# Scheduling of the remaining gate products against the branch stage and its shared weight-staging slots

A Trainium2 kernel in Tile, reviewed for correctness before it was run.

## The reference

~~~python
import math
import jax, jax.numpy as jnp
from jax import lax
import numpy as np
D_MODEL = 1024
BATCH = 1
SEQ = 1024
DEPTH = 1
HEAD_DIM = 64
BLOCK_Q = 128
N_SB_HEADS = 4
DIL_PATTERNS = ((128, 1), (512, 4), (2048, 16))
N_DIL_GROUPS = len(DIL_PATTERNS)
N_DIL_HEADS = 4
N_FOX_HEADS = 4
N_DIFF_HEADS = 4
DIFF_QK_DIM = HEAD_DIM // 2
N_BRANCH = 4
BRANCH_WIDTH = 4 * HEAD_DIM
D_FF = 4 * D_MODEL
RMS_EPS = 1e-6
N_ALIBI = N_DIL_GROUPS * N_DIL_HEADS + N_DIFF_HEADS
SB_W = N_SB_HEADS * HEAD_DIM
DIL_W = N_DIL_GROUPS * N_DIL_HEADS * HEAD_DIM
FOX_W = N_FOX_HEADS * HEAD_DIM
DIFF_QK_W = N_DIFF_HEADS * 2 * DIFF_QK_DIM
DIFF_V_W = N_DIFF_HEADS * HEAD_DIM
GATE_W = N_BRANCH * D_MODEL
SPLIT_SIZES = (SB_W,) * 3 + (DIL_W,) * 3 + (FOX_W,) * 3 + (N_FOX_HEADS,) + (DIFF_QK_W, DIFF_QK_W, DIFF_V_W) + (GATE_W,)
D_IN = sum(SPLIT_SIZES)
SPLIT_OFFSETS = tuple(sum(SPLIT_SIZES[:i + 1]) for i in range(len(SPLIT_SIZES) - 1))
kernel_name = 'hybrid_gated_four_mixer_decoder'
def rms_norm(x, g):
    xf = x.astype(jnp.float32)
    y = xf * lax.rsqrt(jnp.mean(xf * xf, axis=-1, keepdims=True) + RMS_EPS)
    return (y * g.astype(jnp.float32)).astype(x.dtype)
def alibi_slopes():
    return jnp.asarray(2.0 ** (-8.0 * np.arange(1, N_ALIBI + 1) / N_ALIBI), dtype=jnp.float32)
def _stick_breaking(q_blk, k, v, dist):
    z = jnp.einsum('bqhd,bshd->bhqs', q_blk, k).astype(jnp.float32) * (HEAD_DIM ** -0.5)
    strict = dist > 0
    log_keep = jnp.where(strict, jax.nn.log_sigmoid(-z), 0.0)
    log_between = lax.cumsum(log_keep, axis=3, reverse=True) - log_keep
    a = jnp.where(strict, jnp.exp(jax.nn.log_sigmoid(z) + log_between), 0.0)
    return jnp.einsum('bhqs,bshd->bqhd', a.astype(v.dtype), v)
def _dilated(q_blk, k, v, t_idx, slopes):
    outs, lses = [], []
    for g, (window, dil) in enumerate(DIL_PATTERNS):
        dists = dil * jnp.arange(window // dil + 1)
        idx = t_idx[:, None] - dists[None, :]
        valid = idx >= 0
        idx = jnp.maximum(idx, 0)
        kg = jnp.take(k[:, :, g], idx, axis=1)
        vg = jnp.take(v[:, :, g], idx, axis=1)
        s = jnp.einsum('bqhd,bqnhd->bhqn', q_blk[:, :, g], kg).astype(jnp.float32) * (HEAD_DIM ** -0.5)
        s = s - slopes[g][:, None, None] * dists.astype(jnp.float32)
        s = jnp.where(valid, s, -jnp.inf)
        lse = jax.nn.logsumexp(s, axis=-1)
        p = jnp.exp(s - lse[..., None])
        outs.append(jnp.einsum('bhqn,bqnhd->bqhd', p.astype(v.dtype), vg))
        lses.append(lse)
    alpha = jax.nn.softmax(jnp.stack(lses, axis=0), axis=0)
    alpha = jnp.transpose(alpha, (0, 1, 3, 2))[..., None]
    return jnp.sum(alpha.astype(v.dtype) * jnp.stack(outs, axis=0), axis=0)
def _forgetting(q_blk, k, v, cum_blk, cum, dist):
    s = jnp.einsum('bqhd,bshd->bhqs', q_blk, k).astype(jnp.float32) * (HEAD_DIM ** -0.5)
    s = s + jnp.transpose(cum_blk, (0, 2, 1))[..., None] - jnp.transpose(cum, (0, 2, 1))[:, :, None, :]
    p = jax.nn.softmax(jnp.where(dist >= 0, s, -jnp.inf), axis=-1)
    return jnp.einsum('bhqs,bshd->bqhd', p.astype(v.dtype), v)
def _differential(q_blk, k, v, dist, slopes, lam):
    s = jnp.einsum('bqhcd,bshcd->bchqs', q_blk, k).astype(jnp.float32) * (DIFF_QK_DIM ** -0.5)
    s = s - slopes[:, None, None] * dist.astype(jnp.float32)
    p = jax.nn.softmax(jnp.where(dist >= 0, s, -jnp.inf), axis=-1)
    w = p[:, 0] - lam * p[:, 1]
    return jnp.einsum('bhqs,bshd->bqhd', w.astype(v.dtype), v)
def _token_mixers(h, w_in, b_forget, lam, diff_g, diff_out_scale, slopes_dil, slopes_diff):
    bsz, seq, _ = h.shape
    proj = h @ w_in
    (qa, ka, va, qb, kb, vb, qc, kc, vc, f_logit, qd, kd, vd, gate_logit) = jnp.split(proj, SPLIT_OFFSETS, axis=-1)
    qa, ka, va = (a.reshape(bsz, seq, N_SB_HEADS, HEAD_DIM) for a in (qa, ka, va))
    qb, kb, vb = (a.reshape(bsz, seq, N_DIL_GROUPS, N_DIL_HEADS, HEAD_DIM) for a in (qb, kb, vb))
    qc, kc, vc = (a.reshape(bsz, seq, N_FOX_HEADS, HEAD_DIM) for a in (qc, kc, vc))
    qd, kd = (a.reshape(bsz, seq, N_DIFF_HEADS, 2, DIFF_QK_DIM) for a in (qd, kd))
    vd = vd.reshape(bsz, seq, N_DIFF_HEADS, HEAD_DIM)
    log_f = jax.nn.log_sigmoid(f_logit.astype(jnp.float32) + b_forget.astype(jnp.float32))
    cum = jnp.cumsum(log_f, axis=1)
    s_idx = jnp.arange(seq)
    def block(q0):
        t_idx = q0 + jnp.arange(BLOCK_Q)
        dist = t_idx[:, None] - s_idx[None, :]
        sl = lambda a: lax.dynamic_slice_in_dim(a, q0, BLOCK_Q, axis=1)
        return (_stick_breaking(sl(qa), ka, va, dist),
                _dilated(sl(qb), kb, vb, t_idx, slopes_dil),
                _forgetting(sl(qc), kc, vc, sl(cum), cum, dist),
                _differential(sl(qd), kd, vd, dist, slopes_diff, lam))
    o_a, o_b, o_c, o_d = lax.map(block, jnp.arange(seq // BLOCK_Q) * BLOCK_Q)
    unblock = lambda o: jnp.moveaxis(o, 0, 1).reshape(bsz, seq, o.shape[3], o.shape[4])
    o_d = rms_norm(unblock(o_d), diff_g) * diff_out_scale
    ys = jnp.stack([unblock(o_a), unblock(o_b), unblock(o_c), o_d], axis=2)
    return ys.reshape(bsz, seq, N_BRANCH, BRANCH_WIDTH), gate_logit
def setup_inputs(seed: int = 0) -> dict:
    key = jax.random.key(seed)
    ks = jax.random.split(key, 16)
    nrm = lambda k, shape, scale: jax.random.normal(k, shape, jnp.float32) * scale
    return {
        'x': nrm(ks[0], (BATCH, SEQ, D_MODEL), 1.0),
        'mix_norm_g': 1.0 + nrm(ks[1], (DEPTH, D_MODEL), 0.05),
        'w_in': nrm(ks[2], (DEPTH, D_MODEL, D_IN), D_MODEL ** -0.5),
        'b_forget': jax.random.uniform(ks[3], (DEPTH, N_FOX_HEADS), jnp.float32, 1.0, 4.0),
        'lambda_q1': nrm(ks[4], (DEPTH, DIFF_QK_DIM), 0.1),
        'lambda_k1': nrm(ks[5], (DEPTH, DIFF_QK_DIM), 0.1),
        'lambda_q2': nrm(ks[6], (DEPTH, DIFF_QK_DIM), 0.1),
        'lambda_k2': nrm(ks[7], (DEPTH, DIFF_QK_DIM), 0.1),
        'diff_norm_g': 1.0 + nrm(ks[8], (DEPTH, HEAD_DIM), 0.05),
        'w_branch': nrm(ks[9], (DEPTH, N_BRANCH, BRANCH_WIDTH, D_MODEL), BRANCH_WIDTH ** -0.5),
        'w_out': nrm(ks[10], (DEPTH, D_MODEL, D_MODEL), D_MODEL ** -0.5),
        'mlp_norm_g': 1.0 + nrm(ks[11], (DEPTH, D_MODEL), 0.05),
        'w_up': nrm(ks[12], (DEPTH, D_MODEL, D_FF), D_MODEL ** -0.5),
        'w_down': nrm(ks[13], (DEPTH, D_FF, D_MODEL), D_FF ** -0.5),
        'final_norm_g': 1.0 + nrm(ks[14], (D_MODEL,), 0.05),
    }
def reference(x, mix_norm_g, w_in, b_forget, lambda_q1, lambda_k1, lambda_q2, lambda_k2, diff_norm_g, w_branch, w_out, mlp_norm_g, w_up, w_down, final_norm_g):
    bsz, seq, _ = x.shape
    slopes = alibi_slopes()
    n0, n1 = N_DIL_HEADS, N_DIL_HEADS + N_DIFF_HEADS
    slopes_dil = jnp.stack([slopes[:n0], slopes[n1:n1 + N_DIL_HEADS], slopes[n1 + N_DIL_HEADS:]], axis=0)
    slopes_diff = slopes[n0:n1]
    for l in range(DEPTH):
        lambda_init = 0.8 - 0.6 * math.exp(-0.3 * l)
        lam = (jnp.exp(jnp.sum(lambda_q1[l].astype(jnp.float32) * lambda_k1[l].astype(jnp.float32)))
               - jnp.exp(jnp.sum(lambda_q2[l].astype(jnp.float32) * lambda_k2[l].astype(jnp.float32))) + lambda_init)
        h = rms_norm(x, mix_norm_g[l])
        ys, gate_logit = _token_mixers(h, w_in[l], b_forget[l], lam, diff_norm_g[l], 1.0 - lambda_init, slopes_dil, slopes_diff)
        branch = jnp.einsum('bsnc,ncd->bsnd', ys, w_branch[l])
        gates = jax.nn.sigmoid(gate_logit.reshape(bsz, seq, N_BRANCH, D_MODEL))
        x = x + jnp.sum(gates * branch, axis=2) @ w_out[l]
        h = rms_norm(x, mlp_norm_g[l])
        x = x + jnp.square(jax.nn.relu(h @ w_up[l])) @ w_down[l]
    return rms_norm(x, final_norm_g)
_drawn_inputs = setup_inputs
def setup_inputs(seed=0):
    import zlib
    import numpy as np
    out = dict(_drawn_inputs(seed))
    spreads = {}
    factors = {'lambda_k1': 3.351, 'lambda_q2': 6.506, 'lambda_k2': 6.227, 'diff_norm_g': 2.957}
    for name, (base, spread) in spreads.items():
        noise = np.random.default_rng([zlib.crc32(name.encode()), seed]).standard_normal(out[name].shape)
        drawn = base * np.exp(spread * noise) if base else spread * noise
        out[name] = __import__('jax').numpy.asarray(drawn.astype(out[name].dtype))
    for name, factor in factors.items():
        out[name] = (out[name] * factor).astype(out[name].dtype)
    return out
~~~

## The kernel before

This version deadlocked:

~~~text
DeadlockException: Deadlock detected!
Tile wr_2332_10933 (needed by I-10936, InstDMACopy from kernel.py::103) is waiting for a slot of tag 'wr' of pool 'wp' (bufs=4); all of that tag's slots are held by wr_2318_10836, wr_2319_10837, wr_2320_10840, wr_2321_10841.
Tile go_2368_11099 (needed by I-11100, InstDMACopy from kernel.py::263) is waiting for a slot of tag 'go' of pool 'gate' (bufs=2); all of that tag's slots are held by go_2347_11003, go_2359_11054.
Tile gq_2367_11098 (needed by I-11101, InstDMACopy from kernel.py::265) is waiting for a slot of tag 'gq' of pool 'gate' (bufs=2); all of that tag's slots are held by gq_2346_11002, gq_2358_11053.
Tile sg_2397_11226 (needed by I-11227, InstDMACopy from kernel.py::978) is waiting for a slot of tag 'sg' of pool 'gate' (bufs=15); all of that tag's slots are held by sg_2322_10907, sg_2323_10910, sg_2335_10939, sg_2336_10942, sg_2342_10980, sg_2343_10983, sg_2354_11031, sg_2355_11034, sg_2363_11076, sg_2364_11079, sg_2375_11127, sg_2376_11130, sg_2384_11172, sg_2385_11175, sg_2396_11223.
Tile yh_2416_11327 (needed by I-11331, InstTensorCopy from kernel.py::970) is waiting for a slot of tag 'ysp' of pool 'gate' (bufs=6); all of that tag's slots are held by yh_2324_10913, yh_2328_10923, yh_2412_11317, yl_2325_10914, yl_2329_10924, yl_2413_11318.
[cut]
~~~

Parts that the change does not touch are left out, as marked.

~~~python
import math
from contextlib import ExitStack
from itertools import chain, cycle
import numpy as np
import concourse.bass as bass
import concourse.tile as tile
from concourse import mybir
from concourse.masks import make_identity
from concourse._compat import with_exitstack
F32 = mybir.dt.float32
F32R = mybir.dt.float32r
BF16 = mybir.dt.bfloat16
I32 = mybir.dt.int32
AF = mybir.ActivationFunctionType
ALU = mybir.AluOpType
AX = mybir.AxisListType
PSUM = bass.MemoryType.PSUM
DRAM = bass.MemoryType.DRAM
P = 128
T = 1024
H = 512
D = 1024
NT = T // P
NK = D // P
NH = NK // 2
DFF = 4096
EPS = 1e-6
BIG = 1e30
SB_Q, SB_K, SB_V = 0, 256, 512
DIL_Q, DIL_K, DIL_V = 768, 1536, 2304
FOX_Q, FOX_K, FOX_V = 3072, 3328, 3584
DIF_Q, DIF_K, DIF_V = 3844, 4100, 4356
GATE = 4612
SLOPES = [float(np.float32(2.0 ** (-8.0 * j / 16))) for j in range(1, 17)]
DIL_SLOPES = (SLOPES[0:4], SLOPES[8:12], SLOPES[12:16])
DIF_SLOPES = SLOPES[4:8]
DILATION = (1, 4, 8)
BEFORE = ("", "vp", "v", "p", "pp", "vaaaapppp")
AFTER = ("aaaa", "aa", "a", "a", "aa", "aa")
MID = ("", "pppp")
N_PROD = (0, 9, 9, 9, 9, 10, 9)
N_GATE = 8
NU_DIL = 6
EVAC_LEAD = 1000
W_AT = 2
NORM_AT = 2
ORDER_N = (3, 2, 0, 1)
NWR, NWH, NS, NPT, NQK = 4, 4, 5, 6, 12
LAM_INIT = 0.8 - 0.6 * math.exp(0.0)
# ... lines 50 to 70 left out
):
# ... lines 72 to 75 left out
    dram = ctx.enter_context(tc.tile_pool(name="dram", bufs=1, space=DRAM))
    const = ctx.enter_context(tc.tile_pool(name="const", bufs=1))
    wp = ctx.enter_context(tc.tile_pool(name="wp", bufs=1))
    small = ctx.enter_context(tc.tile_pool(name="small", bufs=1))
    ident = const.tile([P, P], F32, name="ident")
    make_identity(nc, ident)
    ident_b = const.tile([P, P], BF16, name="ident_b")
    nc.vector.tensor_copy(ident_b, ident)
    half_neg = const.tile([P, 1], F32, name="half_neg")
    nc.vector.memset(half_neg, -0.5)
    one_col = const.tile([P, 1], F32, name="one_col")
    nc.vector.memset(one_col, 1.0)
    zero_col = const.tile([P, 1], F32, name="zero_col")
    nc.vector.memset(zero_col, 0.0)
    eps_col = const.tile([P, 1], F32, name="eps_col")
# ... lines 91 to 95 left out
    def wpiece(src, shape, eng=None):
        n = int(np.prod(shape))
        raw = wp.tile([P, 520], F32, tag="wr", bufs=NWR, name=nm("wr"))[:, :n]
        hi = wp.tile([P, 520], F32R, tag="wh", bufs=NWH, name=nm("wh"))[:, :n]
        lo = wp.tile([P, 520], F32R, tag="wl", bufs=NWH, name=nm("wl"))[:, :n]
# ... lines 101 to 114 left out
    def wcols(w, off, n, eng=None):
        kk = 512 // n if n <= 256 else 2
        kk = max(1, kk)
        res = []
        for j in range(NK // kk):
            src = w[j * kk * P:(j + 1) * kk * P, off:off + n].rearrange("(k p) c -> p k c", p=P)
            hi, lo = wpiece(src, (kk, n), eng)
# ... lines 122 to 136 left out
    def rstd_of(ss, n):
        nc.vector.tensor_scalar(ss, ss, 1.0 / n, EPS, op0=ALU.mult, op1=ALU.add)
        rs = small.tile([P, 1], F32, tag="rs", bufs=4, name=nm("rs"))
# ... lines 140 to 142 left out
    def rms_rstd(xt, sq, n):
        ss = small.tile([P, 1], F32, tag="ss", bufs=4, name=nm("ss"))
        nc.scalar.activation(sq, xt, AF.Square, accum_out=ss)
        return rstd_of(ss, n)
    def norm_transpose(xt, rs, g_bc, t, xn, pspool, tag):
# ... lines 148 to 150 left out
        for b in range(2):
            ps = pspool.tile([P, 4, P], F32, tag=tag, name=nm("nt"))
# ... lines 153 to 157 left out
    ys_d = [[dram.tile([P, T], F32, name=f"ys_{n}_{p}") for p in range(2)] for n in range(4)]
    yd_d = [dram.tile([P, T], F32, name=f"yd_{p}") for p in range(2)]
    dil_d = [[dram.tile([P, T], F32, name=f"dil_{g}_{p}") for p in range(2)] for g in range(3)]
    st_d = [dram.tile([2, 4, T], F32, name=f"st_{g}") for g in range(3)]
    dw_d = dram.tile([3, 4, T], F32, name="dw")
    cum_d = dram.tile([4, T], F32, name="cum")
    hT_pool = tc.tile_pool(name="hT", bufs=1, side="right")
    hT_pool_c = ctx.enter_context(ExitStack())
    hTp = hT_pool_c.enter_context(hT_pool)
    hq = {(kh, th): [hTp.tile([P, NH, H], F32R, name=f"hT{s}_{kh}{th}") for s in "hl"]
# ... lines 168 to 170 left out
    t_d = {i: [dram.tile([P, NH, H], F32, name=f"{i}{s}_d") for s in "hl"] for i in ("t1", "t2", "t3", "t4")}
    GPAIRS = [(n, d) for n in ORDER_N for d in range(NK // 2)]
    gl_d = {(n, dm): dram.tile([P, T], F32, name=f"gl_{n}_{dm}") for n in ORDER_N for dm in range(NK)}
    gu_d = {p: dram.tile([P, H], F32, name=nm("gu")) for p in GPAIRS}
    ge_d = {p: dram.tile([P, H], F32, name=nm("ge")) for p in GPAIRS}
    QUARTERS = (("a11", 0, 0), ("a12", NH, 0), ("a22", NH, P), ("a21", 0, P))
# ... lines 177 to 185 left out
    def wsplit2(i):
        hi, lo = (wp.tile([P, 520], F32R, tag=s, bufs=NWH, name=nm(s))[:, :H] for s in ("wh", "wl"))
# ... lines 188 to 200 left out
    def wr_slot():
        return wp.tile([P, 520], F32, tag="wr", bufs=NWR, name=nm("wr"))[:, :H]
# ... lines 203 to 279 left out
    with ExitStack() as actx:
        ps_lin = actx.enter_context(tc.tile_pool(name="ps_lin", bufs=3, space=PSUM))
        ps_sc = actx.enter_context(tc.tile_pool(name="ps_sc", bufs=2, space=PSUM))
        ps_t = actx.enter_context(tc.tile_pool(name="ps_t", bufs=2, space=PSUM))
        ps_o = actx.enter_context(tc.tile_pool(name="ps_o", bufs=1, space=PSUM))
        ap_ = actx.enter_context(tc.tile_pool(name="att", bufs=1, reuse_waits="tile"))
        g_bc = ap_.tile([P, D], F32, tag="s", bufs=NS, name="g_bc")
        for t in range(NT):
            xt = ap_.tile([P, D], F32, tag="qk", bufs=NQK, name=nm("xt"))
# ... lines 289 to 293 left out
            xn = ap_.tile([P, D], F32, tag="s", bufs=NS, name=nm("xn"))
            norm_transpose(xt, None, g_bc, t, xn, ps_t, "t")
        mask_sb = const.tile([P, P], BF16, name="mask_sb")
        nc.gpsimd.memset(mask_sb, 0.0)
        nc.gpsimd.affine_select(mask_sb, mask_sb, pattern=[[-1, P]], base=-1, channel_multiplier=1,
                                compare_op=ALU.is_ge, fill=-BIG)
        mask_fox = const.tile([P, P], BF16, name="mask_fox")
        nc.gpsimd.memset(mask_fox, 0.0)
        nc.gpsimd.affine_select(mask_fox, mask_fox, pattern=[[-1, P]], base=0, channel_multiplier=1,
                                compare_op=ALU.is_ge, fill=BIG)
        ones_blk_f = wp.tile([P, P], F32, tag="wr", bufs=NWR, name="ones_blk_f")
        nc.vector.memset(ones_blk_f, 0.0)
        nc.vector.memset(ones_blk_f[0:64, 0:64], 1.0 / 64)
        nc.vector.memset(ones_blk_f[64:128, 64:128], 1.0 / 64)
        ones_blk = const.tile([P, P], F32R, name="ones_blk")
        nc.vector.tensor_copy(ones_blk, ones_blk_f)
        cmask = const.tile([32, 32], F32, name="cmask")
        nc.vector.memset(cmask, 1.0)
        nc.gpsimd.affine_select(cmask, cmask, pattern=[[1, 32]], base=-1, channel_multiplier=-1,
                                compare_op=ALU.is_ge, fill=0.0)
        cm3 = cmask.rearrange("p (h b) -> p h b", h=4)
        nc.gpsimd.affine_select(cm3, cm3, pattern=[[-8, 4], [0, 8]], base=0, channel_multiplier=1,
                                compare_op=ALU.is_ge, fill=0.0)
        lam_in = wp.tile([P, 520], F32, tag="wr", bufs=NWR, name="lam_in")[:, :128].rearrange("p (a b) -> p a b", a=4)
        for i, a in enumerate((lambda_q1, lambda_k1, lambda_q2, lambda_k2)):
            nc.sync.dma_start(lam_in[:, i], a[0:1, :].to_broadcast([P, 32]))
        lam_pr = const.tile([P, 2, 32], F32, name="lam_pr")
        nc.vector.tensor_mul(lam_pr[:, 0], lam_in[:, 0], lam_in[:, 1])
        nc.vector.tensor_mul(lam_pr[:, 1], lam_in[:, 2], lam_in[:, 3])
        lam_s = const.tile([P, 2], F32, name="lam_s")
        nc.vector.reduce_sum(lam_s, lam_pr, axis=AX.X)
        lam_e = const.tile([P, 2], F32, name="lam_e")
        nc.scalar.activation(lam_e, lam_s, AF.Exp)
        neg_lam = const.tile([P, 1], F32, name="neg_lam")
        nc.vector.tensor_sub(neg_lam, lam_e[:, 1:2], lam_e[:, 0:1])
        nc.vector.tensor_scalar_add(neg_lam, neg_lam, -float(np.float32(LAM_INIT)))
        dg_col = const.tile([P, 1], F32, name="dg_col")
# ... lines 331 to 333 left out
        bf_row = const.tile([P, 4], F32, name="bf_row")
        nc.sync.dma_start(bf_row, b_forget[0:1, :].to_broadcast([P, 4]))
        di = ap_.tile([P, T], I32, tag="s", bufs=NS, name="di")
        nc.gpsimd.iota(di, pattern=[[-1, T]], base=896, channel_multiplier=1)
        dist = ap_.tile([P, T], F32, tag="s", bufs=NS, name="dist")
        nc.vector.tensor_copy(dist, di)
        nc.gpsimd.affine_select(dist, dist, pattern=[[-1, T]], base=896, channel_multiplier=1,
                                compare_op=ALU.is_ge, fill=BIG)
        dist_w = ap_.tile([P, 256], F32, name="dist_w")
        nc.gpsimd.affine_select(dist_w, dist[:, 768:1024], pattern=[[1, 256]], base=0, channel_multiplier=-1,
                                compare_op=ALU.is_ge, fill=BIG)
        dist_c = ap_.tile([P, P], F32, name="dist_c")
        par = ap_.tile([P, P], I32, tag="ptile", bufs=NPT, name="par")
# ... lines 347 to 349 left out
        def qk_tile(n):
            return ap_.tile([P, T], F32R, tag="qk", bufs=NQK, name=nm(n))
# ... lines 352 to 359 left out
        def lin_T(off, evac):
            ws = w_next(off, P)
            for th in range(2):
                ps = ps_lin.tile([P, 512], F32, tag="lin", name=nm("lin"))
                mm3(ps, [(ws[k], hT(k, th * H, H)) for k in range(NK)])
                with tc.high_priority(offset=EVAC_LEAD):
                    evac(th, ps)
# ... lines 367 to 389 left out
        def proj_v(voff, fl=None, v_d=None):
            n = 260 if fl is not None else 256
            ws = w_next(voff, n)
            if v_d is not None:
                stage = ap_.tile([P, 2, 2, 4, P], F32R, tag="v", bufs=3, name=nm("vs"))
            else:
                vt = [ap_.tile([P, NT, 2, P], F32R, tag="v", bufs=3, name=nm("v")) for _ in range(2)]
            per = 1 if fl is not None else 2
            for b0 in range(0, NT, per):
                ps = ps_lin.tile([P, 512], F32, tag="lin", name=nm("linv"))
                for j in range(per):
                    pairs = [(hT(k, (b0 + j) * P, P), ws[k]) for k in range(NK)]
                    if fl is not None:
                        mm3(ps[:, :n], pairs)
# ... lines 404 to 423 left out
        qk_d = {(w, g, pr): dram.tile([P, T], F32, name=f"{w}d_{g}_{pr}")
                for w in "qk" for g in range(3) for pr in range(2)}
        v_d = [[dram.tile([T, 4 * 64], F32, name=f"vd_{g}_{p}") for p in range(2)] for g in range(3)]
        def ahead_proj(w, g, pr):
# ... lines 428 to 433 left out
            for th in range(2):
                ps = ps_lin.tile([P, 512], F32, tag="lin", name=nm("lin"))
                mm3(ps, [(ws[k], hT(k, th * H, H)) for k in range(NK)])
                pss.append(ps)
            w_prefetch()
            for th in range(2):
                o = wp.tile([P, 520], F32, tag="wr", bufs=NWR, name=nm("gs"))[:, :H]
# ... lines 441 to 449 left out
        def gate_first(p):
            ws = w_next(*w_cols("a", *p))
            ps = ps_lin.tile([P, 512], F32, tag="lin", name=nm("lg"))
            for k in range(NK):
                (ah, al), (bh, bl) = ws[k], hT(k, 0, H)
                nc.tensor.matmul(ps, ah, bh, start=k == 0, stop=False, skip_group_check=True)
                nc.tensor.matmul(ps, ah, bl, start=False, stop=False, skip_group_check=True)
                nc.tensor.matmul(ps, al, bh, start=False, stop=k == NK - 1, skip_group_check=True)
                if k % NH < NH - 1:
                    continue
                if k == NK - 1:
                    w_prefetch()
                o = wp.tile([P, 520], F32, tag="wr", bufs=NWR, name=nm("gs"))[:, :H]
# ... lines 463 to 499 left out
        def make_t():
            for k in range(NH):
# ... lines 502 to 510 left out
                for i, o in (("t1", x11), ("t2", x22), ("t3", x12), ("t4", x21)):
                    hi, lo = (ap_.tile([P, H], F32R, tag="ptile", bufs=NPT, name=nm("tsp")) for _ in range(2))
# ... lines 513 to 516 left out
        def s_tile(n):
            return ap_.tile([P, T + 8], F32, tag="s", bufs=NS, name=nm(n))
        def stat(n, w=1):
            return small.tile([P, w], F32, tag="st", bufs=24, name=nm(n))
# ... lines 521 to 523 left out
        def pv(o_ps, groups):
# ... lines 525 to 532 left out
            for bank in banks:
                n = sum(len(g[2]) for g in bank) * P
                ps = ps_t.tile([P, 512], F32, tag="t", name=nm("pt"))
# ... lines 536 to 540 left out
                hi = ap_.tile([P, 512], F32R, tag="ptile", bufs=NPT, name=nm("pth"))
                lo = ap_.tile([P, 512], F32R, tag="ptile", bufs=NPT, name=nm("ptl"))
# ... lines 543 to 552 left out
        def o_evac(o_ps, y, h, th, dil):
            tmp = ap_.tile([64, 512], F32, tag="ptile", bufs=NPT, name=nm("otmp"))
# ... lines 555 to 579 left out
        def y_tile():
            return ap_.tile([P, T], F32, tag="y", bufs=1, name=nm("y"))
        def attend_sb(pr, q, k, kl, vt):
            y = y_tile()
            for h in range(2):
                for th in range(2):
                    o_ps = ps_o.tile([P, 512], F32, tag="o", name=nm("o"))
                    for qt in (2 * th, 2 * th + 1):
                        rows = []
                        for i in (2 * qt, 2 * qt + 1):
# ... lines 590 to 593 left out
                            for c, n in ch:
                                ps = ps_sc.tile([P, 512], F32, tag="sc", name=nm("sc"))[:, :n]
# ... lines 596 to 610 left out
        def fox_cum(fl):
            n = 32
            f = fl.rearrange("p h b -> p (h b)")
            fx = ap_.tile([P, 512], F32, tag="ptile", bufs=NPT, name="fx")
# ... lines 615 to 624 left out
            ps = ps_t.tile([P, 512], F32, tag="t", name="cum_ps")
            nc.tensor.transpose(ps[:n, :P], t3, ident)
            ls = small.tile([n, P], F32, name="ls")
            nc.scalar.copy(ls, ps[:n, :P])
            cm = small.tile([n, P], F32, name="cm")
            nc.vector.tensor_tensor_scan(cm, one_col[:n].to_broadcast([n, P]), ls, 0.0, op0=ALU.mult, op1=ALU.add)
            nc.tensor.matmul(ps[:n, P:P + 1], cmask, cm[:, P - 1:P], start=True, stop=True, skip_group_check=True)
            off = small.tile([n, 1], F32, name="off")
# ... lines 633 to 636 left out
            cq = small.tile([P, 4, NT], F32, name="cq")
            nc.vector.tensor_scalar_mul(cq.rearrange("p h b -> p (h b)"), ps[:, 256:256 + n], -1.0)
            return cq
        def attend_fox(pr, q, k, kl, vt, cq):
            y = y_tile()
            for h in range(2):
                hh = 2 * pr + h
                row = ap_.tile([P, T], F32, tag="s", bufs=NS, name=nm("cr"))
                nc.sync.dma_start(row, cum_d[hh:hh + 1, :].to_broadcast([P, T]))
                for th in range(2):
                    o_ps = ps_o.tile([P, 512], F32, tag="o", name=nm("o"))
                    for qt in (2 * th, 2 * th + 1):
                        rows = []
                        for i in (2 * qt, 2 * qt + 1):
# ... lines 651 to 655 left out
                            for ci, (c, n) in enumerate(chunks(w)):
                                ps = ps_sc.tile([P, 512], F32, tag="sc", name=nm("sc"))[:, :n]
# ... lines 658 to 674 left out
        def proj_diff(pr):
            res = []
            for off, scale, pat in ((DIF_Q + pr * P, -(32 ** -0.5), (0, 1, 0, 1)), (DIF_K + pr * P, 1.0, (0, 0, 1, 1))):
                st_ = ap_.tile([P, 2, T], F32R, tag="v", bufs=3, name=nm("dst"))
# ... lines 679 to 693 left out
        def attend_diff(pr, qs, ks, vt):
            y = y_tile()
            for h in range(2):
                bias = ap_.tile([P, T], F32, tag="s", bufs=NS, name=nm("tb"))
                nc.vector.tensor_scalar_mul(bias, dist, DIF_SLOPES[2 * pr + h])
                for th in range(2):
                    o_ps = ps_o.tile([P, 512], F32, tag="o", name=nm("o"))
                    for qt in (2 * th, 2 * th + 1):
                        rows = []
                        for i in (2 * qt, 2 * qt + 1):
# ... lines 704 to 706 left out
                            for c2 in range(2):
# ... lines 708 to 710 left out
                                for ci, (c, n) in enumerate(chunks(w)):
                                    ps = ps_sc.tile([P, 512], F32, tag="sc", name=nm("sc"))[:, :n]
# ... lines 713 to 731 left out
        def diff_norm(pr, th):
# ... lines 733 to 735 left out
            sp = ap_.tile([P, T + 8], F32R, tag="s", bufs=NS, name=nm("sp"))
# ... lines 737 to 741 left out
            def later():
                ps = ps_t.tile([P, 512], F32, tag="t", name=nm("rms"))
# ... lines 744 to 756 left out
        def attend_dil(g, pr, ops, vt, mnl):
            dil = DILATION[g]
            y = y_tile()
            for h in range(2):
# ... lines 761 to 764 left out
                bias = ap_.tile([P, 256], F32, tag="dbias", bufs=2, name=nm("db"))[:, :wd]
                nc.vector.tensor_scalar_mul(bias, dist_c if g == 2 else dist_w, slope)
                for th in range(2):
                    o_ps = ps_o.tile([P, 512], F32, tag="o", name=nm("o"))
                    for qt in (2 * th, 2 * th + 1):
# ... lines 770 to 772 left out
                        for j in range(2):
# ... lines 774 to 780 left out
                            ps = ps_sc.tile([P, 512], F32, tag="sc", name=nm("sc"))[:, :n]
# ... lines 782 to 798 left out
        def dil_stats(g, mnl):
            ps = ps_t.tile([P, 512], F32, tag="t", name=nm("stp"))
            nc.tensor.transpose(ps[:64, :P], mnl.rearrange("p a h b -> p (a h b)"), ident)
            sb = small.tile([64, P], F32, tag="stt", bufs=2, name=nm("stt"))
# ... lines 803 to 811 left out
        def unit_fox(pr):
            if pr == 0:
                fl = small.tile([P, 4, NT], F32, name="fl")
# ... lines 815 to 828 left out
        def plan_ahead(kinds):
            plan.extend(w_cols(*next(todo[i])) for i in kinds)
        for i in range(len(units)):
            u, pr = divmod(i, 2)
# ... lines 833 to 853 left out
        vts = [ap_.tile([P, NT, 2, P], F32R, tag="v", bufs=3, name=nm("v"))]
        gw = ap_.tile([P, 4 * H], F32, tag="v", bufs=3, name="gw")
        vts.append(ap_.tile([P, NT, 2, P], F32R, tag="v", bufs=3, name=nm("v")))
        land = ap_.tile([P, T], F32, tag="qk", bufs=NQK, name="land")
        sets = [[qk_tile(n) for n in ("q", "k", "kl")] for _ in range(3)]
        go = [ap_.tile([P, T], F32, tag="qk", bufs=NQK, name=nm("go")) for _ in range(2)]
# ... lines 860 to 862 left out
        go_ = cycle([t[:, i * H:(i + 1) * H] for t in go for i in range(2)])
        slots = (lambda: next(gw_), wr_slot)
        def bank():
            return ps_lin.tile([P, 512], F32, tag="lin", name=nm("lg"))
# ... lines 867 to 880 left out
        load_t("t1", (1, 0))
        fill = chain(gate_middle(GPAIRS, slots, bank, lambda: next(go_), got),
                     gate_last(GPAIRS[:-N_GATE], slots[0], bank, lambda: next(go_)))
        def products(n):
            for _ in range(n):
                next(fill, None)
        products(N_PROD[0])
        mnls = []
        for i in range(NU_DIL):
            g, pr = divmod(i, 2)
            if pr == 0:
                mnls.append(small.tile([P, 2, 4, NT], F32, tag="mnl", bufs=2, name=nm("mnl")))
            def ops(h):
                head_next()
                return ready[2 * i + h]
            attend_dil(g, pr, ops, vts[i % 2], mnls[g])
            if pr == 1:
                dil_stats(g, mnls[g])
            products(N_PROD[i + 1])
            if NORM_AT < i <= NORM_AT + 4:
                norm()
            if NORM_AT <= i < NORM_AT + 4:
                norm = diff_norm(*divmod(i - NORM_AT, 2))
        products(1000)
        got = [load_last(p, wr_slot, wr_slot) for p in GPAIRS[-N_GATE:][:2]]
    psA = ctx.enter_context(tc.tile_pool(name="psA", bufs=4, space=PSUM, reuse_waits="tile"))
    psB = ctx.enter_context(tc.tile_pool(name="psB", bufs=4, space=PSUM, reuse_waits="tile"))
    m_ctx = ctx.enter_context(ExitStack())
    gm_c = ctx.enter_context(ExitStack())
    gm = gm_c.enter_context(tc.tile_pool(name="gm", bufs=1, reuse_waits="tile"))
    sums_x1 = [gm.tile([P, NK * 512], F32, name=f"mg_{th}") for th in range(2)]
    merged = [[s[:, dm * 512:(dm + 1) * 512] for s in sums_x1] for dm in range(NK)]
    with tc.tile_pool(name="gate", bufs=1, reuse_waits="tile") as gp:
        def load_y(n, p, th):
            yr = gp.tile([P, 512], F32, tag="yr", bufs=6, name=nm("yr"))
            nc.sync.dma_start(yr, ys_d[n][p][:, th * 512:(th + 1) * 512])
            return yr
        def dil_weights():
            raw, tok = (gp.tile([32, 6 * P], F32, name=n) for n in ("dwr", "dwt"))
            mns, ls = [], []
            for kind, lst in ((0, mns), (1, ls)):
                for g, dil in enumerate(DILATION):
                    c = slice((3 * kind + g) * P, (3 * kind + g + 1) * P)
                    if g == 0:
                        nc.sync.dma_start(raw[:, c], st_d[g][kind].rearrange("h (b p) -> (h b) p", p=P))
                        lst.append(raw[:, c])
                        continue
                    for h in range(4):
                        nc.sync.dma_start(raw[8 * h:8 * h + 8, c].rearrange("b (r n) -> b r n", r=dil),
                                          st_d[g][kind][h].rearrange("(r b n) -> b r n", r=dil, b=NT))
                    nc.vector.tensor_copy(tok[:, c].rearrange("p (n r) -> p r n", r=dil),
                                          raw[:, c].rearrange("p (r n) -> p r n", r=dil))
                    lst.append(tok[:, c])
            mall = tok[:, 0:P]
            nc.vector.tensor_tensor(mall, mns[0], mns[1], op=ALU.min)
            nc.vector.tensor_tensor(mall, mall, mns[2], op=ALU.min)
            for g in range(3):
                nc.vector.tensor_sub(mns[g], mns[g], mall)
                nc.scalar.activation(mns[g], mns[g], AF.Exp, scale=-1.0)
                nc.vector.tensor_mul(ls[g], ls[g], mns[g])
            nc.vector.tensor_add(ls[0], ls[0], ls[1])
            nc.vector.tensor_add(ls[0], ls[0], ls[2])
            nc.vector.reciprocal(ls[1], ls[0])
            for g in range(3):
                nc.vector.tensor_mul(mns[g], mns[g], ls[1])
                nc.scalar.dma_start(dw_d[g].rearrange("h (b p) -> (h b) p", p=P), mns[g])
        def dil_sum(p, th):
            sl = slice(th * 512, th * 512 + 512)
            acc = None
            for g in range(3):
                o, w = (gp.tile([P, 512], F32, tag="yr", bufs=6, name=nm("dow")) for _ in range(2))
                nc.sync.dma_start(o, dil_d[g][p][:, sl])
                for h in range(2):
                    nc.sync.dma_start(w[64 * h:64 * h + 64],
                                      dw_d[g, 2 * p + h:2 * p + h + 1, sl].to_broadcast([64, 512]))
                nc.vector.tensor_mul(o, o, w)
                if acc is None:
                    acc = o
                else:
                    nc.vector.tensor_add(acc, acc, o)
            return acc
        def split_y(n):
            ys = []
            for p in range(2):
                hi = gp.tile([P, T], F32R, tag="ysp", bufs=6, name=nm("yh"))
                lo = gp.tile([P, T], F32R, tag="ysp", bufs=6, name=nm("yl"))
                for th in range(2):
                    sl = slice(th * 512, th * 512 + 512)
                    yr = dil_sum(p, th) if n == 1 else load_y(n, p, th)
                    nc.scalar.copy(hi[:, sl], yr)
                    nc.vector.tensor_sub(lo[:, sl], yr, hi[:, sl].bitcast(F32))
                ys.append((hi, lo))
            return ys
        def gate(n, dm, ths):
            res = {}
            for th in ths:
                sg = gp.tile([P, 512], F32, tag="sg", bufs=15, name=nm("sg"))
                nc.sync.dma_start(sg, gl_d[n, dm][:, th * 512:th * 512 + 512])
                nc.scalar.activation(sg, sg, AF.Sigmoid)
                res[th] = sg
            return res
        def w_br(n, dm):
            dp = dm - dm % 2
            return wpiece(w_branch[n, :, dp * P:(dp + 2) * P].rearrange("(k p) c -> p k c", p=P), (2, 256))
        def branch(n, dm, th, w, ys, sg):
            sl = slice(th * 512, th * 512 + 512)
            pb = psB.tile([P, 512], F32, tag="b", name=nm("pb"))
            c = slice((dm % 2) * P, (dm % 2) * P + P)
            mm3(pb, [((w[0][:, k, c], w[1][:, k, c]), (ys[k][0][:, sl], ys[k][1][:, sl])) for k in range(2)])
            m = merged[dm][th]
            if n == ORDER_N[0]:
                nc.vector.tensor_mul(m, pb, sg)
                return
            nc.vector.tensor_mul(sg, pb, sg)
            add = (nc.vector, nc.gpsimd)[0 if n == ORDER_N[-1] else th].tensor_add
            if n != ORDER_N[-1]:
                add(m, m, sg)
            else:
                add(sg, m, sg)
                nc.scalar.copy(mh[th][:, dm], sg)
                nc.vector.tensor_sub(ml[th][:, dm], sg, mh[th][:, dm].bitcast(F32))
        dil_weights()
        seq = [(n, dm, (0, 1)) for n in ORDER_N[:-1] for dm in range(NK)]
        seq += [(ORDER_N[-1], dm, (0,)) for dm in range(NK)]
        fill = gate_last(GPAIRS[-N_GATE:], lambda: gp.tile([P, 512], F32, tag="gq", bufs=2, name=nm("gq")),
                         lambda: psA.tile([P, 512], F32, tag="a", name=nm("pg")),
                         lambda: gp.tile([P, 512], F32, tag="go", bufs=2, name=nm("go")), got)
        nxt = gate(*seq[0])
        for i, (n, dm, ths) in enumerate(seq):
            if i == NK:
                hT_pool_c.close()
                mp = m_ctx.enter_context(tc.tile_pool(name="mp", bufs=1, reuse_waits="tile", side="right"))
                m_ = {(s, th): mp.tile([P, NK, 512], F32R, name=f"m{s}_{th}")
                      for s, th in (("l", 1), ("h", 1), ("h", 0), ("l", 0))}
                mh, ml = ([m_[s, th] for th in range(2)] for s in "hl")
            if i % NK == 0:
                ys = split_y(n)
            if dm % 2 == 0:
                w = w_br(n, dm)
            sgs = nxt
            if i + 1 < len(seq):
                nxt = gate(*seq[i + 1])
            for th in ths:
                branch(n, dm, th, w, ys, sgs[th])
            if i < NK:
                next(fill, None)
        x1 = [sums_x1[b // 2][:, b % 2 * 2 * D:(b % 2 + 1) * 2 * D].rearrange("p (t d) -> p t d", t=2)
              for b in range(NT // 2)]
        ss4 = small.tile([P, NT, 4], F32, name="ss4")
        def load_x1(th):
            for b in (2 * th, 2 * th + 1):
                nc.sync.dma_start(x1[b], x[2 * b * P:2 * (b + 1) * P, :].rearrange("(t p) d -> p t d", p=P))
        def out_proj(b, c, ws):
            cs = slice(c * 256, c * 256 + 256)
            ps = psA.tile([P, 2, 256], F32, tag="a", name=nm("po"))
            for j in range(2):
                th, tk = divmod(2 * b + j, 4)
                ts_ = slice(tk * P, (tk + 1) * P)
                mm3(ps[:, j], [((mh[th][:, k, ts_], ml[th][:, k, ts_]), ws[k]) for k in range(NK)])
            nc.vector.tensor_add(x1[b][:, :, cs], x1[b][:, :, cs], ps)
            for j in range(2):
                sq = small.tile([P, 512], BF16, tag="sq", bufs=1, name=nm("sq"))[:, :256]
                nc.scalar.activation(sq, x1[b][:, j, cs], AF.Square, accum_out=ss4[:, 2 * b + j, c:c + 1])
        load_x1(0)
        left = list(range(NK))
        sgs = [gate(n, dm, (1,))[1] for dm in left]
        for c in range(3):
            for b in range(2):
                for dm in [left.pop(0) for _ in range(min(len(left), 1 if b else 2))]:
                    if dm % 2 == 0:
                        w = w_br(n, dm)
                    branch(n, dm, 1, w, ys, sgs[dm])
                if b == 0:
                    ws = wcols(w_out, c * 256, 256, nc.vector)
                out_proj(b, c, ws)
        assert not left
        load_x1(1)
    NPAIR = DFF // 256
    APART = 3
    PRODUCTS = (("a11", "b11"), ("s2", "t2"), ("a12", "b21"), ("s1", "t1"), ("s3", "t3"), ("s4", "b22"),
                ("a22", "t4"))
    x1_d = [dram.tile([P, D], F32, name=f"x1_{t}") for t in range(NT)]
    h2a_c = ctx.enter_context(ExitStack())
    h2a = h2a_c.enter_context(tc.tile_pool(name="h2a", bufs=1, reuse_waits="tile", side="right"))
    rw_c = ctx.enter_context(ExitStack())
    rwp = rw_c.enter_context(tc.tile_pool(name="rwp", bufs=1, reuse_waits="tile", side="right"))
    tb = {i: [h2a.tile([P, NH, H], F32R, name=f"{i}{s}") for s in "hl"] for i in ("b11", "b21", "b22")}
    for i, m in (("t2", mh[0]), ("t1", ml[0]), ("t3", mh[1]), ("t4", ml[1])):
        tb[i] = [m[:, 0:NH], m[:, NH:NK]]
    raw = [rwp.tile([P, 2, NH, P], F32, name=f"raw_{t}") for t in range(NH)]
    g2_bc = rwp.tile([P, D], F32, name="g2_bc")
    nc.sync.dma_start(g2_bc, mlp_norm_g[0:1, :].to_broadcast([P, D]))
    def split(o, i):
        nc.scalar.copy(o[0], i)
        nc.vector.tensor_sub(o[1], i, o[0].bitcast(F32))
    def part(i, t):
        return [o[:, :, t * P:(t + 1) * P] for o in tb[i]]
    def norm2(t):
        xt = x1[t // 2][:, t % 2]
        nc.scalar.dma_start(x1_d[t], xt)
        ss = small.tile([P, 1], F32, tag="ss", bufs=4, name=nm("ss"))
        nc.vector.reduce_sum(ss, ss4[:, t], axis=AX.X)
        rs = rstd_of(ss, D)
        xn = rwp.tile([P, D], F32, tag="xn", bufs=1, name=nm("xn"))
        nc.vector.scalar_tensor_tensor(xn, xt, rs, g2_bc, op0=ALU.mult, op1=ALU.mult)
        pss = []
        for b in range(2):
            ps = psB.tile([P, NH, P], F32, tag="b", name=nm("nt"))
            for i in range(NH):
                nc.tensor.transpose(ps[:, i], xn[:, (NH * b + i) * P:(NH * b + i + 1) * P], ident)
            pss.append(ps)
            if t < NH:
                split(part(("b11", "b21")[b], t), ps)
                nc.scalar.copy(raw[t][:, b], ps)
        if t >= NH:
            b12, b22 = pss
            t -= NH
            b11, b21 = raw[t][:, 0], raw[t][:, 1]
            t1, t2 = (rwp.tile([P, NH, P], F32, tag=i, bufs=2, name=nm(i)) for i in ("t1", "t2"))
            nc.vector.tensor_sub(t1, b12, b11)
            nc.vector.tensor_sub(t2, b22, t1)
            split(part("t2", t), t2)
            split(part("b22", t), b22)
            split(part("t1", t), t1)
            nc.gpsimd.tensor_sub(b11, t2, b11)
            nc.gpsimd.tensor_sub(b21, b21, t2)
    def load_pair(j):
        res = {}
        for n, k0, c0 in (("a11", 0, 0), ("a12", NH, 0), ("a22", NH, P), ("a21", 0, P)):
            src = w_up[k0 * P:(k0 + NH) * P, j * 256 + c0:j * 256 + c0 + P].rearrange("(k p) c -> p k c", p=P)
            if j == 1:
                q = wp.tile([P, 520], F32, tag="wr", bufs=NWR, name=nm("wr"))[:, :H]
            elif j == 0 or j % 2:
                q = next(slot_q)
            else:
                q = up_.tile([P, H], F32, tag="wq", bufs=4, name=nm("wq"))
            nc.sync.dma_start(q.rearrange("p (a b) -> p a b", a=NH), src)
            res[n] = q
        return res
    def wsplit(i):
        o = [wp.tile([P, 520], F32R, tag=s, bufs=NWH, name=nm(s))[:, :H] for s in ("wh", "wl")]
        split(o, i)
        return o
    sa_d = {}
    slots = [[s[:, i * H:(i + 1) * H] for i in range(8)] for s in sums_x1]
    slot_q, slot_c, slot_s = cycle(slots[0][:4]), cycle(slots[0][4:] + slots[1][4:]), cycle(slots[1][:4])
    def up_pair(j, q, c1, c2):
        def ctile(n):
            if c2 if n[0] == "o" else c1:
                return next(slot_c)
            return up_.tile([P, H], F32, tag="c", bufs=8, name=nm(n))
        s1, s2 = next(slot_s), next(slot_s)
        pss = {}
        t_ = {}
        def prod(n, key, stop):
            a_, b_ = PRODUCTS[n]
            start = key not in pss
            if start:
                pool, tag = ((psA, "a"), (psB, "b"))[key in "zw"]
                pss[key] = pool.tile([P, H], F32, tag=tag, name=nm("pu"))
            ps = pss[key]
            wh, wl = wsplit({"s1": s1, "s2": s2, "s3": q["a21"], "s4": q["a12"]}.get(a_, q.get(a_)))
            bh, bl = tb[b_]
            for k in range(NH):
                w_, v_ = wh[:, k * P:(k + 1) * P], wl[:, k * P:(k + 1) * P]
# ... lines 1146 to 1179 left out
        def end():
# ... lines 1181 to 1186 left out
            for n, o in (("a11", r11), ("a12", u), ("a22", v), ("s1", o1), ("s2", o2), ("s3", r12), ("s4", o4)):
                sa_d[n, j] = dram.tile([P, H], F32, name=f"sa_{n}_{j}")
# ... lines 1189 to 1202 left out
    for i in ("s", "p1", "p2", "p6", "p5", "t3", "p7", "p3", "t4", "p4"):
        if i[0] == "t":
            for t in range(NH):
                split(part(i, t), raw[t][:, "34".index(i[1])])
            if i == "t4":
                rw_c.close()
                up_c = ctx.enter_context(ExitStack())
                up_ = up_c.enter_context(tc.tile_pool(name="up", bufs=1, reuse_waits="tile"))
# ... lines 1211 to 1227 left out
    pre = ctx.enter_context(tc.tile_pool(name="pre", bufs=1, reuse_waits="tile", side="right"))
    dn = ctx.enter_context(tc.tile_pool(name="dn", bufs=1, reuse_waits="tile"))
    lo_, hi_ = slice(0, H), slice(H, D)
    b12r = [dn.tile([P, H], F32, name=f"b12_{j}") for j in range(NPAIR)]
    t3r = [dn.tile([P, H], F32, name=f"t3_{j}") for j in range(NPAIR)]
    def load_b(j, r, c, o=None):
        f0 = (2 * j + r) * P
        if o is None:
            o = wp.tile([P, 520], F32, tag="wr", bufs=NWR, name=nm("br"))[:, :H]
# ... lines 1237 to 1264 left out
    def operands(n, j):
        a_, b_ = PRODUCTS[n]
        s = next(slot_s)
        nc.sync.dma_start(s, sa_d[a_, j])
        r = rhs(b_, j)
        if (n, j) == (0, 0):
            return wsplit(s), wsplit(r)
        sh = [pre.tile([P, H], F32R, tag=g, bufs=3, name=nm(g)) for g in ("sh", "sl")]
        split(sh, s)
        return sh, wsplit(r)
    def down(n, key, last, apart=0):
        start = key not in banks
        if start:
            pool, tag = ((psA, "a"), (psB, "b"))[key in "wz"]
            banks[key] = [pool.tile([P, H], F32, tag=tag, name=nm("pd")) for _ in range(NH)]
# ... lines 1280 to 1298 left out
    def sq_sum(t, c):
        sq = small.tile([P, 512], BF16, tag="sq", bufs=1, name=nm("sq"))
        nc.scalar.activation(sq, x2[t][:, c * H:(c + 1) * H], AF.Square, accum_out=ssf[:, t, c:c + 1])
    def finish(t, c):
        sq_sum(t, c)
        ss = small.tile([P, 1], F32, tag="ss", bufs=4, name=nm("ss"))
# ... lines 1305 to 1315 left out
    us = [pre.tile([P, H], F32, name=f"u_{t}") for t in range(NH)]
    x2 = [dn.tile([P, D], F32, name=f"x2_{t}") for t in range(NT)]
    gf_bc = pre.tile([P, D], F32, name="gf_bc")
    ssf = dn.tile([P, NT, 2], F32, name="ssf")
# ... lines 1320 to 1345 left out
_INS = ['x', 'mix_norm_g', 'w_in', 'b_forget', 'lambda_q1', 'lambda_k1', 'lambda_q2', 'lambda_k2', 'diff_norm_g',
        'w_branch', 'w_out', 'mlp_norm_g', 'w_up', 'w_down', 'final_norm_g']
_OUTS = [((1, 1024, 1024), 'float32')]
def kernel(**inputs):
# ... lines 1350 to 1356 left out
    for name in _INS:
        a = _np.ascontiguousarray(inputs[name])
        arrays[f"in_{name}_dram"] = a
        args.append(nc.dram_tensor(f"in_{name}_dram", a.shape, _mybir.dt.from_np(a.dtype), kind="ExternalInput").ap())
    for i, (shape, dtype) in enumerate(_OUTS):
        dt = _mybir.dt.from_np(_np.dtype(dtype))
        args.append(nc.dram_tensor(f"out_{i}_dram", shape, dt, kind="ExternalOutput").ap())
# ... lines 1364 to 1369 left out
~~~

## The change

The last eight gate pairs are computed by a generator, `gate_last`, interleaved with the first branch of the gated merge. The operands of its first two pairs are prefetched during attention into the four `wr` staging slots. The change runs those two pairs before the branch loop begins, so that the slots return to the pool before `w_br` asks for branch weights. The other six pairs remain interleaved, one per `dm` step.

~~~diff
--- before.py
+++ after.py
@@ -1004,8 +1004,10 @@
         seq += [(ORDER_N[-1], dm, (0,)) for dm in range(NK)]
         fill = gate_last(GPAIRS[-N_GATE:], lambda: gp.tile([P, 512], F32, tag="gq", bufs=2, name=nm("gq")),
                          lambda: psA.tile([P, 512], F32, tag="a", name=nm("pg")),
                          lambda: gp.tile([P, 512], F32, tag="go", bufs=2, name=nm("go")), got)
+        next(fill)
+        next(fill)
         nxt = gate(*seq[0])
         for i, (n, dm, ths) in enumerate(seq):
             if i == NK:
                 hT_pool_c.close()
@@ -1021,9 +1023,9 @@
             if i + 1 < len(seq):
                 nxt = gate(*seq[i + 1])
             for th in ths:
                 branch(n, dm, th, w, ys, sgs[th])
-            if i < NK:
+            if i < NK - 2:
                 next(fill, None)
         x1 = [sums_x1[b // 2][:, b % 2 * 2 * D:(b % 2 + 1) * 2 * D].rearrange("p (t d) -> p t d", t=2)
               for b in range(NT // 2)]
         ss4 = small.tile([P, NT, 4], F32, name="ss4")
~~~

## The check

The check is the build for the chip, then a run in the instruction-level simulator with its race detector on. The run must end, and the outputs must be finite and agree with the reference within bounds. The ways it can end:

A. it passes
B. a data race: two accesses to the same memory (SBUF, PSUM or DRAM) that nothing orders, a PSUM bank conflict among them
C. a semaphore race: a wait that different increments can meet, or an increment or clear that is not ordered with a wait and can change what the wait sees
D. deadlock or hang: instructions wait on each other for ever, whether the build finds the cycle, the simulator stops, or the run times out
E. NaN or inf turns up in an output or on the way
F. wrong values: finite, but they differ from the reference by more than the check allows
G. a read of memory that was never written or still holds another tile's data, or an access out of bounds
H. the build refuses the kernel: no space, an operand or instruction that the hardware rules do not allow, or a check of the builder such as low-precision accumulation
I. the chip stops the program with an error

## The review, before the run

**The cycle in the old version.**
- `got` fills all four `wr` slots: two `load_last` calls, each with `wr_slot, wr_slot`, give wr_2318 to wr_2321.
- The next `wr` tile is wr_2332, taken by `w_br` at i=0. The old code reached the first fill only after that.
- The fill splits into a `wh` tile, about number 2339. First writes of a tag go in code order, so it had to follow `w_br`'s wh_2333.
- wh_2333 waits on the load of wr_2332, and that closes the cycle. The other tiles listed (`sg`, `go`, `gq`, `ysp`) queue behind it.

**Whether two `next(fill)` calls free all four slots.** The body of `gate_last` is not shown, but the numbers in the deadlock message reveal its footprint.
- At i=0, sg_2336 starts at 10942 and takes three ids. Two branches of eight ids each run to 10960. sg_2342 is 10980, so fill 1 takes 19 ids.
- That matches two tiles, two split operations, one bank, twelve matmuls, one add and one store.
- Fill 2 starts at gq_2346 = 11002. Four ids of loading plus 19 give 11024, six for `w_br` give 11030, and sg_2354 is 11031, as reported.
- Fill 1 already has the full 19, so evacuation and store appear not to be deferred past the yield. Pairs 0 and 1 are therefore finished before `w_br`, and all four `wr` tiles can be released.

**Slots in code order after the change.**
- `wr`: four from `got`, released by the two early fills; then one short-lived tile per `w_br`.
- `wh`/`wl` (4): at most the current `w_br` piece, the next one and one fill tile.
- `gq`/`go` (2): fill 2 loads pair 2, fill 3 loads pair 3 and consumes pair 2, fill 4 loads pair 4 into the freed slot. Two are enough.
- `sg` (15): four live in the loop, eight in the tail.
- `ysp` (6): four live; the next `split_y` comes after the last use at i=7.
- `yr` (6): at most three live in `dil_sum`.
- Up to the tail, every allocation finds a slot in code order. With in-order first writes per tag, reordering of other work cannot make a cycle.

**Product count.** Two early fills plus `if i < NK - 2` (i=0..5) make eight, equal to `N_GATE`. The remaining pairs belong to n=0 and n=1. The first read of their `gl_d` is `gate(*seq[16])`, traced at i=15, after every store. `hT_pool_c.close()` at i=8 also follows the last use of `hT`.

**Tail, least trusted by code order.** In the `out_proj` loop, `ws` holds four `wh` tiles (kk=2, so NK/kk=4), while `w_br` for dm=2 wants a fifth before `out_proj(1, 0, ws)`. This works only by reordering.
- `out_proj(1, 0)` reads `mh[0]`, `ml[0]` and `ws`, none of which depends on the th=1 branch, so it can run and free the slots.
- At c=1 the fourth `ws` piece waits for `branch(5)`, which needs w(4), `sgs[5]`, `ys`, `merged[5][1]` and a `psB` bank, but nothing of that `ws`.
- At c=2 W6 waits for `out_proj(1, 1)`, which is independent of it.
- No cycle is found, and the change does not touch this code.

**PSUM.** `psA` and `psB` have four banks each, eight in all. Each fill uses its own [128, 512] fp32 tile, exactly the 2 KiB bank described in the Trainium skill's "PSUM — Partial Sum Buffer". No two accumulation groups of this stage are open in one bank at the same time.

**SBUF space.** No tile or `bufs` value changes. `gate` is 80 KiB, `gm` 32, `hT` 64 and `wp` about 24.4, with a few KiB of constants. This is tight, but the old build had already handed out slots from these tags.

**Races and values.** Both `got` loads and `gl_d` stores go through tracked tiles. The arithmetic is unchanged; only the order of independent products moves. The x1 reuse of `merged` still follows the last branch of each half.

**Residual risk.** The old build stopped here, so the prefetched `got` path has not been seen in simulation, and the hidden parts of `gate_last` and the later MLP stage are taken on trust.

The place that deserves the least trust is the shared `wr`/`wh` slots, here and in the `out_proj` tail.

A 0.82, B 0.02, C 0.01, D 0.08, E 0.01, F 0.03, G 0.01, H 0.02, I 0.00

Forecast: A.

## The result

The version produced NaN or inf.

~~~text
NonfiniteError: ys_3_1_88 has 65536 nan elements, 100%
~~~

## The repair

A later version passed the same check. Against the failing version:

~~~diff
--- before.py
+++ after.py
@@ -29,27 +29,27 @@
 SB_Q, SB_K, SB_V = 0, 256, 512
 DIL_Q, DIL_K, DIL_V = 768, 1536, 2304
 FOX_Q, FOX_K, FOX_V = 3072, 3328, 3584
 DIF_Q, DIF_K, DIF_V = 3844, 4100, 4356
 GATE = 4612
 SLOPES = [float(np.float32(2.0 ** (-8.0 * j / 16))) for j in range(1, 17)]
 DIL_SLOPES = (SLOPES[0:4], SLOPES[8:12], SLOPES[12:16])
 DIF_SLOPES = SLOPES[4:8]
 DILATION = (1, 4, 8)
-BEFORE = ("", "vp", "v", "p", "pp", "vaaaapppp")
-AFTER = ("aaaa", "aa", "a", "a", "aa", "aa")
+BEFORE = ("", "vp", "pv", "", "pp", "vaaaapppp")
+AFTER = ("aaaa", "aaa", "", "a", "aa", "aa")
 MID = ("", "pppp")
 N_PROD = (0, 9, 9, 9, 9, 10, 9)
 N_GATE = 8
 NU_DIL = 6
 EVAC_LEAD = 1000
 W_AT = 2
-NORM_AT = 2
+NORM_AT = 0
 ORDER_N = (3, 2, 0, 1)
 NWR, NWH, NS, NPT, NQK = 4, 4, 5, 6, 12
 LAM_INIT = 0.8 - 0.6 * math.exp(0.0)
 @with_exitstack
 def kernel_body(
     ctx: ExitStack,
     tc: tile.TileContext,
     x: bass.AP,
     mix_norm_g: bass.AP,
@@ -960,19 +960,19 @@
                     nc.vector.tensor_add(acc, acc, o)
             return acc
         def split_y(n):
             ys = []
             for p in range(2):
                 hi = gp.tile([P, T], F32R, tag="ysp", bufs=6, name=nm("yh"))
                 lo = gp.tile([P, T], F32R, tag="ysp", bufs=6, name=nm("yl"))
                 for th in range(2):
                     sl = slice(th * 512, th * 512 + 512)
-                    yr = dil_sum(p, th) if n == 1 else load_y(n, p, th)
+                    yr = accs[p, th] if n == 1 else load_y(n, p, th)
                     nc.scalar.copy(hi[:, sl], yr)
                     nc.vector.tensor_sub(lo[:, sl], yr, hi[:, sl].bitcast(F32))
                 ys.append((hi, lo))
             return ys
         def gate(n, dm, ths):
             res = {}
             for th in ths:
                 sg = gp.tile([P, 512], F32, tag="sg", bufs=15, name=nm("sg"))
                 nc.sync.dma_start(sg, gl_d[n, dm][:, th * 512:th * 512 + 512])
@@ -1020,18 +1020,20 @@
             if dm % 2 == 0:
                 w = w_br(n, dm)
             sgs = nxt
             if i + 1 < len(seq):
                 nxt = gate(*seq[i + 1])
             for th in ths:
                 branch(n, dm, th, w, ys, sgs[th])
             if i < NK - 2:
                 next(fill, None)
+            if i == 2 * NK:
+                accs = {(p, th): dil_sum(p, th) for p in range(2) for th in range(2)}
         x1 = [sums_x1[b // 2][:, b % 2 * 2 * D:(b % 2 + 1) * 2 * D].rearrange("p (t d) -> p t d", t=2)
               for b in range(NT // 2)]
         ss4 = small.tile([P, NT, 4], F32, name="ss4")
         def load_x1(th):
             for b in (2 * th, 2 * th + 1):
                 nc.sync.dma_start(x1[b], x[2 * b * P:2 * (b + 1) * P, :].rearrange("(t p) d -> p t d", p=P))
         def out_proj(b, c, ws):
             cs = slice(c * 256, c * 256 + 256)
             ps = psA.tile([P, 2, 256], F32, tag="a", name=nm("po"))
~~~

## Which parts matter

Each of these was run through the same check:

- only the part of the repair at lines 38 to 39 (from `BEFORE = ("", "vp", "v", "p", "pp", "vaaaapppp")`) of the failing version: produced NaN or inf, as before
- only the part of the repair at lines 46 to 46 (from `NORM_AT = 2`) of the failing version: passed the check
- only the part of the repair at lines 1029 to 1029 (from `x1 = [sums_x1[b // 2][:, b % 2 * 2 * D:(b % 2 + 1) * 2 * D].rearrange(`) of the failing version: produced NaN or inf, as before

## Why

**The fault.** It lies in the dilated-attention loop, which the change does not touch. The constants are `NU_DIL = 6` and `NORM_AT = 2`. The loop ends each trip with:

- `if NORM_AT < i <= NORM_AT + 4:` then `norm()`
- `if NORM_AT <= i < NORM_AT + 4:` then `norm = diff_norm(*divmod(i - NORM_AT, 2))`

`diff_norm` contains `def later():`, and `norm()` runs what the previous trip left in `norm`. The second half of the normalisation is therefore left to the next trip. Counted out for i = 0 to 5:

- i=2: `diff_norm(0, 0)` is started.
- i=3: (0, 0) is finished and (0, 1) is started.
- i=4: (0, 1) is finished and (1, 0) is started.
- i=5: (1, 0) is finished and (1, 1) is started.
- i=6 would finish (1, 1), but `range(NU_DIL)` ends at 5.

After the loop come `products(1000)` and `got = [...]`, with no further `norm()`. Four halves are started and three are finished. The finishing step of pair 1, half 1 is never traced.

**From there to the message.** `ys_d` is a set of DRAM tiles of [128, 1024] named `ys_{n}_{p}`. The finishing step, whose body is partly left out, must hold the store into `ys_d[3][pr]`. The branch stage starts with n=3, because `ORDER_N = (3, 2, 0, 1)`. Its first `split_y(3)` calls `load_y(3, 1, 1)`, which reads `ys_d[n][p][:, th * 512:(th + 1) * 512]`. That is 128 × 512 = 65536 elements, none of them written. The simulator fills unwritten memory with NaN, hence "ys_3_1_88 has 65536 nan elements, 100%".

**What the change did.** The failing version no longer stops with `DeadlockException`; it reaches a NaN check. The two early `next(fill)` calls are not the cause of the NaN. The same `NORM_AT` and loop stand in the version before, whose deadlock stopped it first.

**The repair.** The line `NORM_AT = 0` removes the fault. Halves are now started at i = 0 to 3 and finished at i = 1 to 4, so all four finish inside the loop. That part alone passed the check. It is a cure, because the missing work is now emitted. It also shows that beginning at i=0 is not too early for the data in `yd_d`.

The rest has nothing to do with the NaN:

- The new `BEFORE` and `AFTER` strings hold the same number of each letter as the old ones, in other places. Alone they still gave NaN.
- The inserted `accs = ...` at `i == 2 * NK` computes `dil_sum` earlier. Alone it still gave NaN.
- `yr = accs[p, th]` concerns n=1 only and depends on the `accs` line. It was not run alone, but `NORM_AT` alone passes without it.

By the same count `NORM_AT = 1`, or one `norm()` after the loop, would also trace all four finishes; neither was run.

**Not settled.** The exact store in the finishing step is not visible, nor is the instruction at which the NaN was noticed.

## On a chip

Yes, it would do harm: the store is missing from the program itself, so the kernel would read whatever bytes that DRAM half held and use them as the output of differential heads 2 and 3 (pair 1) for tokens 512 to 1023. The values might be finite and simply wrong, since the NaN fill belongs to the simulator. This rests on the code; nothing shown says what unwritten HBM contains.

## The review in hindsight

The deadlock analysis held up in so far as the build no longer stopped there. The miss is in how far the unseen region was taken to reach: "The old build stopped here, so the prefetched `got` path has not been seen in simulation, and the hidden parts of `gate_last` and the later MLP stage are taken on trust." A deadlock found when the kernel is built means that no line of that version had been simulated, the attention stage included.

The review also checked `ysp` and `yr` for slots only. It never asked who writes `ys_d`, which `load_y` reads in the changed stage. "Races and values" covered `got` and `gl_d` and then leaned on "The arithmetic is unchanged".

The review did count fills: "Two early fills plus `if i < NK - 2` (i=0..5) make eight, equal to `N_GATE`." The same count on the printed lines `if NORM_AT < i <= NORM_AT + 4:` and `for i in range(NU_DIL):` would have shown it. The last `norm()` needs i = 2 + 4 = 6, and the loop stops at 5. E was given 0.01.

## What to carry to other kernels

When a change removes a deadlock found at build, treat the whole kernel as never run, not only the code near the cycle. For work started in one loop trip and finished in a later one, count starts and finishes with the real constants: the last finish index must lie below the trip count, or a finish must follow the loop. For every DRAM buffer that a stage loads, find the store for each part, half by half.
